# Two-layer decoder trunk: mLSTM, spatial gating, cross-attention and gated feed-forward blocks

A Trainium2 kernel in Tile, and a series of changes to it. Each change is traced through the code, then its result is given.

The kernel runs two layers, each an `ffn`, a `mixer` and a second `ffn`, over 256 tokens held in `h`. Most weights arrive by DMA into `raw` tiles, and `load_split` turns each into a rounded `hi` and a residual `lo`, so that TensorE forms a product from three matmuls accumulated in PSUM. ScalarE and VectorE empty the PSUM tiles, and `boundary` applies the norms, updates `h` and transposes the next block's input. Tags with a fixed number of slots hold the working tiles; in SBUF their pools are `stream` for weights, `act` for large activations, `tmp` and `small` for the rest. Data dependencies, slot releases and the `behind` edges, taken from `hold` and `last`, order the engines.

## The inputs

The reference program's inputs, by name, type and shape:

~~~text
x: float32 [1, 256, 1024]
mem: float32 [1, 256, 1024]
norm_g: float32 [2, 7, 1024]
w_ffn_gu: float32 [2, 2, 1024, 5632]
w_ffn_down: float32 [2, 2, 2816, 1024]
w_in: float32 [2, 1024, 9224]
conv_w: float32 [2, 4, 1024]
conv_b: float32 [2, 1024]
b_i: float32 [2, 4]
b_f: float32 [2, 4]
mlstm_norm_g: float32 [2, 1024]
sgu_ln_g: float32 [2, 1024]
sgu_ln_b: float32 [2, 1024]
sgu_w_s: float32 [2, 4, 128, 128]
sgu_b_s: float32 [2, 4, 128]
w_mkv: float32 [2, 1024, 2048]
w_branch: float32 [2, 3, 1024, 1024]
w_out: float32 [2, 1024, 1024]
~~~

## The kernel

This version passes the check below.

~~~python
from contextlib import ExitStack
import concourse.bass as bass
import concourse.tile as tile
from concourse import mybir
from concourse.masks import make_identity
from concourse._compat import with_exitstack
F32 = mybir.dt.float32
F32R = mybir.dt.float32r
AF = mybir.ActivationFunctionType
ALU = mybir.AluOpType
AX = mybir.AxisListType
P = 128
D = 1024
KT = D // P
S = 256
NT = S // P
DEPTH = 2
NH = 4
DQK = 128
DV = 256
DH = 256
DFF = 2816
FT = DFF // P
EPS = 1e-6
BIG = 1e30
T2 = 8
TAIL = 2
RAW = 4
CONV = 6
FREE = 4
BARE_TAIL = 3
BARE_FREE = 3
C_QK, C_V, C_O, C_I, C_F, C_U, C_SV, C_XQ, C_G = 0, 1024, 2048, 3072, 3076, 3080, 4104, 5128, 6152
@with_exitstack
def decoder_trunk(ctx: ExitStack, tc: tile.TileContext, x, mem, norm_g, w_ffn_gu, w_ffn_down, w_in, conv_w,
                  conv_b, b_i, b_f, mlstm_norm_g, sgu_ln_g, sgu_ln_b, sgu_w_s, sgu_b_s, w_mkv, w_branch,
                  w_out, out):
    nc = tc.nc
    const = ctx.enter_context(tc.tile_pool(name="const", bufs=1))
    stream = ctx.enter_context(tc.tile_pool(name="stream", bufs=4))
    act = ctx.enter_context(tc.tile_pool(name="act", bufs=1))
    tmp = ctx.enter_context(tc.tile_pool(name="tmp", bufs=2))
    small = ctx.enter_context(tc.tile_pool(name="small", bufs=4))
    ps = ctx.enter_context(tc.tile_pool(name="ps", bufs=4, space=bass.MemoryType.PSUM))
    psa = ctx.enter_context(tc.tile_pool(name="psa", bufs=4, space=bass.MemoryType.PSUM))
    h = const.tile([P, NT, D], F32, name="h")
    rowA = tmp.tile([112, P], F32, name="rowA", tag="cv", bufs=3)
    nc.scalar.dma_start(rowA, norm_g.rearrange("l n (k p) -> (l n k) p", p=P))
    for tt in range(NT):
        for q in range(2):
            nc.sync.dma_start(h[:, tt, q * 512:(q + 1) * 512], x[0, tt * P:(tt + 1) * P, q * 512:(q + 1) * 512])
    rowB = tmp.tile([P, P], F32, name="rowB", tag="cv", bufs=3)
    ident = const.tile([P, P], F32, name="ident")
    make_identity(nc, ident)
    upper = const.tile([P, P], F32, name="upper")
    nc.gpsimd.memset(upper, 1.0)
    nc.gpsimd.affine_select(out=upper, in_=upper, compare_op=ALU.is_ge, fill=0.0, base=0, pattern=[[1, P]],
                            channel_multiplier=-1)
    cmask = const.tile([P, S], F32, name="cmask")
    nc.gpsimd.memset(cmask, 0.0)
    nc.gpsimd.affine_select(out=cmask, in_=cmask, compare_op=ALU.is_ge, fill=BIG, base=0, pattern=[[1, S]],
                            channel_multiplier=-1)
    sel = const.tile([NH, NH, P], F32R, name="sel")
    sel_f = tmp.tile([NH, NH, P], F32, name="sel_f", tag="t2", bufs=T2)
    nc.gpsimd.memset(sel_f, 0.0)
    nc.gpsimd.affine_select(out=sel_f, in_=sel_f, compare_op=ALU.not_equal, fill=1.0, base=0,
                            pattern=[[-1, NH], [0, P]], channel_multiplier=1)
    nc.gpsimd.tensor_copy(sel, sel_f)
    ones = const.tile([P, P], F32, name="ones")
    nc.gpsimd.memset(ones, 1.0)
    mhalf = const.tile([P, 1], F32, name="mhalf")
    nc.gpsimd.memset(mhalf, -0.5)
    junk = const.tile([P, 512], mybir.dt.bfloat16, name="junk")
    colA = const.tile([P, 112], F32, name="colA")
    colB = const.tile([P, P], F32, name="colB")
    mgh = const.tile([P, 16], F32, name="mgh")
    def load_consts(src, dst, n):
        pt = ps.tile([P, 512], F32, name="pt", tag="mm")
        nc.tensor.transpose(out=pt[:, :n], in_=src, identity=ident[:n, :n])
        nc.vector.tensor_copy(dst, pt[:, :n])
    def g_col(l, n, k):
        i = (l * 7 + n) * 8 + k
        return colA[:, i:i + 1]
    def b_col(i):
        return colB[:, i:i + 1]
    last = {}
    hold = []
    def behind(*what):
        order = ExitStack()
        for ins in what:
            order.enter_context(tc.issue_after(ins.ins))
        return order
    def load_split(src, a, b):
        raw = stream.tile([P, a, b], F32, name="raw", tag="raw", bufs=RAW)
        last["dma"] = nc.sync.dma_start(raw, src)
        hi = stream.tile([P, a, b], F32R, name="hi", tag="hi", bufs=CONV)
        lo = stream.tile([P, a, b], F32R, name="lo", tag="lo", bufs=CONV)
        with behind(*(hold.pop(0) if hold else [])):
            nc.scalar.copy(hi, raw)
            nc.vector.tensor_tensor(out=lo, in0=raw, in1=hi.bitcast(F32), op=ALU.subtract)
        return hi, lo
    def load_cols(w, c0, n):
        his, los = [], []
        for q in range(2):
            hi, lo = load_rows(w, q * 4 * P, 4, c0, n)
            his += [hi[:, k, :] for k in range(4)]
            los += [lo[:, k, :] for k in range(4)]
        return his, los
    def load_rows(w, r0, k, c0, n):
        return load_split(w[r0:r0 + k * P, c0:c0 + n].rearrange("(k p) c -> p k c", p=P), k, n)
    def rstd_of(src, mul=1.0):
        ss = small.tile([P, 2], F32, name="ss", tag="ss")
        for q in range(2):
            last["act"] = nc.scalar.activation(junk, src[q], AF.Square, scale=1.0 / (32 * mul),
                                               accum_out=ss[:, q:q + 1])
        ms = small.tile([P, 1], F32, name="ms", tag="ms")
        nc.vector.tensor_scalar(out=ms, in0=ss[:, 0:1], scalar1=ss[:, 1:2], scalar2=EPS / (mul * mul),
                                op0=ALU.add, op1=ALU.add)
        rs = small.tile([P, 1], F32, name="rs", tag="rs")
        nc.gpsimd.tensor_tensor(out=rs, in0=ms, in1=mhalf, op=ALU.pow)
        return rs
    def halves(row):
        return [row[:, 0:512], row[:, 512:1024]]
    def scaled_halves(src):
        rs = rstd_of(halves(src))
        xs = []
        for q in halves(src):
            x = tmp.tile([P, 512], F32, name="xs", tag="t2", bufs=T2)
            last["dve"] = nc.vector.tensor_scalar_mul(x, q, rs)
            xs.append(x)
        return xs
    def transpose_in(xs, tt, pts):
        for kt in range(KT):
            nc.tensor.transpose(out=pts[kt // 2][:, kt % 2, tt * P:(tt + 1) * P],
                                in_=xs[kt // 4][:, kt % 4 * P:(kt % 4 + 1) * P], identity=ident)
    def new_pts():
        return [psa.tile([P, 2, S], F32, name="pts", tag="acc") for _ in range(KT // 2)]
    def scaled_split(src, gain, hi, lo):
        last["act"] = nc.scalar.mul(hi, src, gain)
        last["dve"] = nc.vector.scalar_tensor_tensor(out=lo, in0=src, scalar=gain, in1=hi.bitcast(F32), op0=ALU.mult,
                                       op1=ALU.subtract)
    def split(src, hi, lo):
        nc.scalar.copy(hi, src)
        nc.vector.tensor_tensor(out=lo, in0=src, in1=hi.bitcast(F32), op=ALU.subtract)
    def split_x(l, n, pts):
        xh = act.tile([P, KT, S], F32R, name="xh", tag="xh")
        xl = act.tile([P, KT, S], F32R, name="xl", tag="xl")
        for kt in range(KT):
            scaled_split(pts[kt // 2][:, kt % 2, :], g_col(l, n, kt), xh[:, kt, :], xl[:, kt, :])
        return xh, xl
    def product(o, terms):
        n = 3 * len(terms)
        i = 0
        for (ah, al), (bh, bl) in terms:
            for u, v in ((ah, bh), (ah, bl), (al, bh)):
                nc.tensor.matmul(o, u, v, start=(i == 0), stop=(i == n - 1))
                i += 1
    def cols_T(o, wt, c, xt, m=P):
        product(o, [([y[kt][:, c:c + m] for y in wt], [x[:, kt, :] for x in xt]) for kt in range(KT)])
    def pair_T(w, c0, xt):
        wt = load_cols(w, c0, 2 * P)
        o = ps.tile([P, 2, S], F32, name="o", tag="mm")
        for m in range(2):
            cols_T(o[:, m, :], wt, m * P, xt)
        return o
    def rows_mm(o, xt, kt, tt, wt, k, c, first, last):
        (xh, xl), (wh, wl) = xt, wt
        t = slice(tt * P, (tt + 1) * P)
        a, b = xh[:, kt, t], xl[:, kt, t]
        u, v = wh[:, k, c:c + 512], wl[:, k, c:c + 512]
        nc.tensor.matmul(o, a, u, start=first, stop=False)
        nc.tensor.matmul(o, a, v, start=False, stop=False)
        nc.tensor.matmul(o, b, u, start=False, stop=last)
    def group_rows(w, c0, xt, qs=range(4), os_=None):
        os_ = os_ or [ps.tile([P, 512], F32, name="o", tag="mm") for _ in range(NT)]
        for q in qs:
            wt = load_rows(w, q * 2 * P, 2, c0, 512)
            for k in range(2):
                kt = 2 * q + k
                for tt in range(NT):
                    rows_mm(os_[tt], xt, kt, tt, wt, k, 0, kt == 0, kt == KT - 1)
        return os_
    def new_accs():
        return [[psa.tile([P, 512], F32, name="acc", tag="acc") for _ in range(2)] for _ in range(NT)]
    def full_rows(accs, w, n, kts, xs):
        wts = {}
        for tt in range(NT):
            for hf in range(2):
                for kt in kts:
                    if kt not in wts:
                        wts[kt] = load_rows(w, kt * P, 1, 0, D)
                    xt, k = xs(kt)
                    rows_mm(accs[tt][hf], xt, k, tt, wts[kt], 0, hf * 512, kt == 0, kt == n - 1)
    def bcast_row(row, tag, n=D, bufs=1):
        t = tmp.tile([P, n], F32, name="gb", tag=tag, bufs=bufs)
        nc.sync.dma_start(t, row.partition_broadcast(P))
        return t
    def boundary(accs, gb, mul, nxt, fill=(), lead=0):
        pre, ygs = [], []
        for tt in range(NT):
            pre.append(rstd_of(accs[tt], mul))
            ygs.append([])
            for q in range(2):
                t1 = tmp.tile([P, 512], F32, name="t1", tag="t2", bufs=T2)
                nc.vector.tensor_tensor(out=t1, in0=accs[tt][q], in1=gb[:, q * 512:(q + 1) * 512], op=ALU.mult)
                ygs[tt].append(t1)
        squares = last["act"]
        xs, pts = [], []
        for tt in range(NT):
            for q in range(2):
                cs = slice(q * 512, (q + 1) * 512)
                nc.vector.scalar_tensor_tensor(out=h[:, tt, cs], in0=ygs[tt][q], scalar=pre[tt], in1=h[:, tt, cs],
                                               op0=ALU.mult, op1=ALU.add)
                if nxt is None:
                    nc.sync.dma_start(out[0, tt * P:(tt + 1) * P, cs], h[:, tt, cs])
            if nxt is not None:
                with behind(squares):
                    xs.append(scaled_halves(h[:, tt, :]))
                if not lead:
                    pts = pts or new_pts()
                    transpose_in(xs[tt], tt, pts)
        if nxt is None:
            return None
        hold[:] = [[]] * FREE + [[last["act"], last["dve"]]]
        for f in fill[:lead]:
            f()
        if lead:
            pts = new_pts()
            for tt in range(NT):
                transpose_in(xs[tt], tt, pts)
        xt = split_x(*nxt, pts)
        if not lead:
            hold[:] = [[]] * BARE_FREE + [[last["act"], last["dve"]]]
        for f in fill[lead:]:
            f()
        return xt
    def ffn(l, i, xt, nxt, hooks={}, fill=(), lead=0):
        w = w_ffn_gu[l, i]
        accs = None
        hs = {}
        def down(kts):
            full_rows(accs, w_ffn_down[l, i], FT, kts, lambda kt: (hs[kt // 2], kt % 2))
        for j in range(FT // 2):
            pa = pair_T(w, j * 2 * P, xt)
            pb = pair_T(w, DFF + j * 2 * P, xt)
            sa = tmp.tile([P, 2, S], F32, name="sa", tag="t2", bufs=T2)
            nc.scalar.activation(sa, pa, AF.Silu)
            hf = tmp.tile([P, 2, S], F32, name="hf", tag="t2", bufs=T2)
            nc.vector.tensor_tensor(out=hf, in0=sa, in1=pb, op=ALU.mult)
            hh = tmp.tile([P, 2, S], F32R, name="hh", tag="t2", bufs=T2)
            hl = tmp.tile([P, 2, S], F32R, name="hl", tag="t2", bufs=T2)
            split(hf, hh, hl)
            hs[j] = (hh, hl)
            if accs is None:
                accs = new_accs()
            tail = TAIL if nxt is not None else 4
            if 2 * j <= FT - tail and j:
                for k in range(2):
                    down([2 * j - 2 + k])
            if j == 1:
                with behind(last["dma"]):
                    gb = bcast_row(norm_g[l, 4 * i + 1, :], "gb")
            if j in hooks:
                hooks[j]()
        down(list(range(FT - tail, FT)))
        return boundary(accs, gb, 0.5, nxt, fill, lead)
    memT = const.tile([P, KT, S], F32, name="memT")
    mem_xs = []
    def load_mem():
        mrow = act.tile([P, NT, D], F32, name="mrow", tag="qk")
        with behind(last["dma"]):
            nc.sync.dma_start(mrow, mem[0].rearrange("(t p) d -> p t d", p=P))
        nc.sync.dma_start(rowB[0:64, :], conv_w.rearrange("l j (f p) -> (l j f) p", p=P))
        nc.sync.dma_start(rowB[64:80, :], conv_b.rearrange("l (f p) -> (l f) p", p=P))
        nc.sync.dma_start(rowB[80:96, :], mlstm_norm_g.rearrange("l (f p) -> (l f) p", p=P))
        nc.sync.dma_start(rowB[96:112, :], sgu_ln_g.rearrange("l (f p) -> (l f) p", p=P))
        nc.sync.dma_start(rowB[112:128, :], sgu_ln_b.rearrange("l (f p) -> (l f) p", p=P))
        for tt in range(NT):
            mem_xs.append(scaled_halves(mrow[:, tt, :]))
    def transpose_mem():
        for tt in range(NT):
            for k4 in range(KT // 4):
                pt = ps.tile([P, 4, P], F32, name="pt", tag="mm")
                for k in range(4):
                    nc.tensor.transpose(out=pt[:, k, :], in_=mem_xs[tt][k4][:, k * P:(k + 1) * P], identity=ident)
                nc.vector.tensor_copy(memT[:, 4 * k4:4 * k4 + 4, tt * P:(tt + 1) * P], pt)
        load_consts(rowB, colB, P)
        nc.vector.tensor_scalar_mul(mgh, colB[:, 80:96], 0.5)
    kv = {}
    def kv_parts(l):
        def start():
            mh = act.tile([P, KT, S], F32R, name="mh", tag="qk")
            ml = act.tile([P, KT, S], F32R, name="ml", tag="vm")
            for kt in range(KT):
                scaled_split(memT[:, kt, :], g_col(l, 6, kt), mh[:, kt, :], ml[:, kt, :])
            kv[l] = ((mh, ml), [act.tile([P, KT, S], F32R, name="kT", tag=t) for t in ("kT", "ymh")],
                     [act.tile([P, NT, D], F32R, name="vx", tag=t) for t in ("vx", "yml")])
        def k_part(c):
            mt, kT, vx = kv[l]
            o = pair_T(w_mkv[l], c * 2 * P, mt)
            split(o, kT[0][:, 2 * c:2 * c + 2, :], kT[1][:, 2 * c:2 * c + 2, :])
        os_ = {}
        def v_quarter(c, q):
            mt, kT, vx = kv[l]
            os_[c] = group_rows(w_mkv[l], D + c * 512, mt, (q,), os_.get(c))
            if q == 3:
                for tt, o in enumerate(os_[c]):
                    split(o, vx[0][:, tt, c * 512:(c + 1) * 512], vx[1][:, tt, c * 512:(c + 1) * 512])
        return start, ([lambda c=c: k_part(c) for c in range(4)] +
                       [lambda c=c, q=q: v_quarter(c, q) for c in range(2) for q in range(4)])
    def mixer(l, xt, nxt, start=None, fill=(), lead=0):
        gb = bcast_row(norm_g[l, 3, :], "gb")
        w = w_in[l]
        wif = tmp.tile([P, KT, 36], F32, name="wif", tag="t2", bufs=T2)
        nc.gpsimd.memset(wif, 0.0)
        nc.sync.dma_start(wif[:, :, 0:4], w[:, C_F:C_F + 4].rearrange("(k p) c -> p k c", p=P))
        nc.sync.dma_start(wif[:, :, 32:36], w[:, C_I:C_I + 4].rearrange("(k p) c -> p k c", p=P))
        bif = tmp.tile([36, 2], F32, name="bif", tag="bif", bufs=1)
        nc.sync.dma_start(bif[0:4, 0:1], b_f[l, :].unsqueeze(1))
        nc.sync.dma_start(bif[32:36, 0:1], b_i[l, :].unsqueeze(1))
        wifh = tmp.tile([P, KT, 36], F32R, name="wifh", tag="wifh", bufs=1)
        wifl = tmp.tile([P, KT, 36], F32R, name="wifl", tag="wifl", bufs=1)
        split(wif, wifh, wifl)
        bs = bcast_row(sgu_b_s[l].rearrange("g t -> (g t)"), "bs", 512).rearrange("p (g t) -> p g t", g=4)
        ws = tmp.tile([P, 4, P], F32, name="ws", tag="t2", bufs=T2)
        nc.sync.dma_start(ws, sgu_w_s[l].rearrange("g t s -> t g s"))
        wsp = ps.tile([P, 4, P], F32, name="wsp", tag="mm")
        for g in range(4):
            nc.tensor.transpose(out=wsp[:, g, :], in_=ws[:, g, :], identity=ident)
        wsT = tmp.tile([P, 4, P], F32, name="wsT", tag="wsT", bufs=1)
        for g in range(4):
            nc.vector.tensor_tensor(out=wsT[:, g, :], in0=wsp[:, g, :], in1=upper, op=ALU.mult)
        yx = (act.tile([P, KT, S], F32R, name="yxh", tag="yxh"), act.tile([P, KT, S], F32R, name="yxl", tag="yxl"))
        sc = DH ** -0.5
        _, kT, vx = kv[l]
        def scores(hd, qx):
            so_ = psa.tile([P, NT, S], F32, name="so_", tag="acc")
            for tt in range(NT):
                product(so_[:, tt, :], [([x[:, k, tt * P:(tt + 1) * P] for x in qx], [y[:, 2 * hd + k, :] for y in kT])
                                        for k in range(2)])
            nmx = small.tile([P, NT], F32, name="nmx", tag="nmx")
            nc.vector.tensor_reduce(out=nmx, in_=so_, axis=AX.X, op=ALU.max)
            nc.vector.tensor_scalar_mul(nmx, nmx, -sc)
            sm = small.tile([P, NT], F32, name="sm", tag="sm")
            pr = tmp.tile([P, NT, S], F32, name="pr", tag="t2", bufs=T2)
            for tt in range(NT):
                nc.scalar.activation(pr[:, tt, :], so_[:, tt, :], AF.Exp, bias=nmx[:, tt:tt + 1], scale=sc,
                                     accum_out=sm[:, tt:tt + 1])
            nc.vector.reciprocal(sm, sm)
            return pr, sm
        def probs_T(pr, sm):
            pt = psa.tile([P, 2, S], F32, name="pt", tag="acc")
            for tt in range(NT):
                nc.vector.tensor_scalar_mul(pr[:, tt, :], pr[:, tt, :], sm[:, tt:tt + 1])
                for k in range(2):
                    nc.tensor.transpose(out=pt[:, k, tt * P:(tt + 1) * P], in_=pr[:, tt, k * P:(k + 1) * P],
                                        identity=ident)
            pT = [tmp.tile([P, 2, S], F32R, name="pT", tag="t2", bufs=T2) for _ in range(2)]
            split(pt, *pT)
            return pT
        def attend(hd, pT):
            o = psa.tile([P, 2, S], F32, name="o", tag="acc")
            for m in range(2):
                f = 2 * hd + m
                product(o[:, m, :], [([x[:, k, f * P:(f + 1) * P] for x in vx], [y[:, k, :] for y in pT])
                                     for k in range(2)])
            sl = slice(2 * hd, 2 * hd + 2)
            split(o, yx[0][:, sl, :], yx[1][:, sl, :])
        vm = act.tile([P, NT, NH, DV + 1], F32, name="vm", tag="vm")
        nc.gpsimd.memset(vm[:, :, :, DV:DV + 1], 1.0)
        def proj_v(c):
            for tt, o in enumerate(group_rows(w, C_V + c * 512, xt)):
                nc.scalar.copy(vm[:, tt, 2 * c:2 * c + 2, 0:DV], o.rearrange("p (a b) -> p a b", a=2))
        def proj_xq(c):
            qx = [tmp.tile([P, 2, S], F32R, name="qx", tag="t2", bufs=T2) for _ in range(2)]
            split(pair_T(w, C_XQ + c * 2 * P, xt), *qx)
            return qx
        def scan(pad, in0, in1, op0, op):
            za, zb = (tmp.tile([NH, P + S], F32, name="z", tag=f"z{q}", bufs=1) for q in range(2))
            nc.gpsimd.memset(za[:, 0:P], pad)
            nc.gpsimd.memset(zb[:, 0:P], pad)
            nc.vector.tensor_tensor(out=za[:, P:], in0=in0, in1=in1, op=op0)
            d = 1
            while d < S:
                nc.vector.tensor_tensor(out=zb[:, P:], in0=za[:, P:], in1=za[:, P - d:P + S - d], op=op)
                za, zb, d = zb, za, 2 * d
            return za[:, P:]
        qx0 = proj_xq(0)
        qx1 = proj_xq(1)
        rwp = ps.tile([P, 512], F32, name="rwp", tag="mm")
        nc.tensor.matmul(rwp, ones, wsT.rearrange("p g t -> p (g t)"), start=True, stop=True)
        rw = tmp.tile([P, 4, P], F32, name="rw", tag="rw", bufs=1)
        nc.scalar.copy(rw, rwp.rearrange("p (g t) -> p g t", g=4))
        zif = ps.tile([P, 512], F32, name="zif", tag="mm")
        cols_T(zif[:36, :S], ([wifh[:, k, :] for k in range(KT)], [wifl[:, k, :] for k in range(KT)]), 0, xt, 36)
        zi = tmp.tile([NH, S], F32, name="zi", tag="zi", bufs=1)
        nc.scalar.activation(zi, zif[32:36, :S], AF.Identity, bias=bif[32:36, 0:1])
        fa = tmp.tile([NH, S], F32, name="fa", tag="fa", bufs=1)
        nc.scalar.activation(fa, zif[0:4, :S], AF.Abs, bias=bif[0:4, 0:1])
        fm = tmp.tile([NH, S], F32, name="fm", tag="fm", bufs=1)
        nc.vector.tensor_scalar(out=fm, in0=zif[0:4, :S], scalar1=bif[0:4, 0:1], scalar2=0.0, op0=ALU.add,
                                op1=ALU.min)
        nc.scalar.activation(fa, fa, AF.Exp, scale=-1.0)
        nc.scalar.activation(fa, fa, AF.Ln, bias=1.0)
        s0 = scores(0, qx0)
        qx2 = proj_xq(2)
        s1 = scores(1, qx1)
        cf = tmp.tile([NH, S], F32, name="cf", tag="cf", bufs=1)
        nc.vector.tensor_copy(cf, scan(0.0, fm, fa, ALU.subtract, ALU.add))
        qx3 = proj_xq(3)
        p0 = probs_T(*s0)
        s2 = scores(2, qx2)
        cc = tmp.tile([NH, S], F32, name="cc", tag="fa", bufs=1)
        nc.vector.tensor_tensor(out=cc, in0=zi, in1=cf, op=ALU.subtract)
        cm = scan(-BIG, zi, cf, ALU.subtract, ALU.max)
        cms = [tmp.tile([NH, S], F32R, name="cms", tag=("zi", "cm")[q], bufs=1) for q in range(2)]
        split(cm, *cms)
        em = tmp.tile([NH, S], F32, name="em", tag="fm", bufs=1)
        nc.vector.tensor_tensor(out=em, in0=cf, in1=cm, op=ALU.add)
        proj_v(0)
        attend(0, p0)
        p1 = probs_T(*s1)
        s3 = scores(3, qx3)
        ptc = ps.tile([P, NT, 2, NH], F32, name="ptc", tag="mm")
        for tt in range(NT):
            nc.tensor.transpose(out=ptc[:, tt, 0, :], in_=cc[:, tt * P:(tt + 1) * P], identity=ident[:NH, :NH])
            nc.tensor.transpose(out=ptc[:, tt, 1, :], in_=em[:, tt * P:(tt + 1) * P], identity=ident[:NH, :NH])
        ccT = tmp.tile([P, NT, NH], F32, name="ccT", tag="ccT", bufs=1)
        nc.vector.tensor_copy(ccT, ptc[:, :, 0, :])
        emT = tmp.tile([P, NT, NH], F32, name="emT", tag="emT", bufs=1)
        nc.scalar.activation(emT, ptc[:, :, 1, :], AF.Exp, scale=-1.0)
        proj_v(1)
        attend(1, p1)
        p2 = probs_T(*s2)
        qk = act.tile([P, KT, S], F32, name="qk", tag="qk")
        for c in range(4):
            o = pair_T(w, C_QK + c * 2 * P, xt)
            if c == 0:
                attend(2, p2)
                p3 = probs_T(*s3)
            if c == 1:
                attend(3, p3)
            for m in range(2):
                f = 2 * c + m
                cv = tmp.tile([P, S], F32, name="cv", tag="cv", bufs=3)
                nc.vector.tensor_scalar(out=cv, in0=o[:, m, :], scalar1=b_col((l * 4 + 3) * 8 + f),
                                        scalar2=b_col(64 + l * 8 + f), op0=ALU.mult, op1=ALU.add)
                for d in range(1, 4):
                    nc.vector.scalar_tensor_tensor(
                        out=cv[:, d:], in0=o[:, m, :S - d], scalar=b_col((l * 4 + 3 - d) * 8 + f),
                        in1=cv[:, d:], op0=ALU.mult, op1=ALU.add)
                nc.scalar.activation(qk[:, f, :], cv, AF.Silu)
        mg = act.tile([P, KT, S], F32, name="mg", tag="kT")
        def gate(b, c):
            gt = tmp.tile([P, 2, S], F32, name="gt", tag="t2", bufs=T2)
            nc.scalar.activation(gt, pair_T(w, C_G + b * D + c * 2 * P, xt), AF.Tanh, scale=0.5)
            return gt
        def branch(i, b, y, c, gt, mt=None):
            sl = slice(2 * c, 2 * c + 2)
            o = pair_T(w_branch[l, b], c * 2 * P, y)
            if i == 0:
                nc.vector.scalar_tensor_tensor(out=mg[:, sl, :], in0=gt, scalar=1.0, in1=o, op0=ALU.add,
                                               op1=ALU.mult)
                return
            nc.vector.scalar_tensor_tensor(out=gt, in0=gt, scalar=1.0, in1=o, op0=ALU.add, op1=ALU.mult)
            nc.vector.tensor_tensor(out=mg[:, sl, :], in0=mg[:, sl, :], in1=gt, op=ALU.add)
            if mt is not None:
                nc.scalar.mul(mt[0][:, sl, :], mg[:, sl, :], 0.5)
                nc.vector.scalar_tensor_tensor(out=mt[1][:, sl, :], in0=mg[:, sl, :], scalar=0.5,
                                               in1=mt[0][:, sl, :].bitcast(F32), op0=ALU.mult, op1=ALU.subtract)
        ym = (act.tile([P, KT, S], F32R, name="ymh", tag="ymh"), act.tile([P, KT, S], F32R, name="yml", tag="yml"))
        def out_gate(hd):
            so = tmp.tile([P, 2, S], F32, name="so", tag="t2", bufs=T2)
            nc.scalar.activation(so, pair_T(w, C_O + hd * 2 * P, xt), AF.Tanh, scale=0.5)
            for m in range(2):
                nc.vector.tensor_scalar(out=so[:, m, :], in0=so[:, m, :], scalar1=1.0,
                                        scalar2=mgh[:, l * 8 + 2 * hd + m:l * 8 + 2 * hd + m + 1], op0=ALU.add,
                                        op1=ALU.mult)
            return so
        def decayed(hd):
            st = psa.tile([P, 512], F32, name="st", tag="acc")
            mb = psa.tile([P, 512], F32, name="mb", tag="acc")
            kk, qq = qk[:, 4 + hd, :], qk[:, hd, :]
            nc.tensor.matmul(st[:, 0:S], kk[:, 0:P], qq, start=True, stop=True)
            nc.tensor.matmul(st[:, S:S + P], kk[:, P:S], qq[:, P:S], start=True, stop=True)
            for q in range(2):
                nc.tensor.matmul(mb[:, :S], sel[:, hd, :], cms[q], start=(q == 0), stop=(q == 1))
            dd = tmp.tile([P, S + P], F32, name="dd", tag="t2", bufs=T2)
            nc.vector.scalar_tensor_tensor(out=dd[:, 0:S], in0=mb[:, 0:S], scalar=ccT[:, 0, hd:hd + 1],
                                           in1=cmask, op0=ALU.subtract, op1=ALU.max)
            nc.vector.scalar_tensor_tensor(out=dd[:, S:], in0=mb[:, P:S], scalar=ccT[:, 1, hd:hd + 1],
                                           in1=cmask[:, 0:P], op0=ALU.subtract, op1=ALU.max)
            nc.scalar.activation(dd, dd, AF.Exp, scale=-1.0)
            sd = tmp.tile([P, S + P], F32, name="sd", tag="t2", bufs=T2)
            nc.vector.scalar_tensor_tensor(out=sd, in0=st[:, 0:S + P], scalar=DQK ** -0.5, in1=dd, op0=ALU.mult,
                                           op1=ALU.mult)
            return sd
        def retrieve(hd, sd):
            nums = [psa.tile([P, 512], F32, name="num", tag="acc") for _ in range(NT)]
            yr = [tmp.tile([P, DV], F32, name="yr", tag="cv", bufs=3) for tt in range(NT)]
            nc.tensor.matmul(nums[0][:, 0:DV + 1], sd[:, 0:P], vm[:, 0, hd, :], start=True, stop=True)
            nc.tensor.matmul(nums[1][:, 0:DV + 1], sd[:, P:S], vm[:, 0, hd, :], start=True, stop=False)
            nc.tensor.matmul(nums[1][:, 0:DV + 1], sd[:, S:S + P], vm[:, 1, hd, :], start=False, stop=True)
            for tt in range(NT):
                num = nums[tt]
                bst = small.tile([P, 6], F32, name="bst", tag="bst")
                nc.vector.bn_stats(bst, num[:, 0:DV])
                mv = small.tile([P, 2], F32, name="mv", tag="mv")
                nc.vector.bn_aggr(mv, bst)
                dn = small.tile([P, 2], F32, name="dn", tag="dn")
                nc.vector.tensor_scalar(out=dn[:, 0:1], in0=num[:, DV:DV + 1], scalar1=-1.0,
                                        scalar2=emT[:, tt, hd:hd + 1], op0=ALU.mult, op1=ALU.max)
                nc.vector.tensor_tensor(out=dn[:, 1:2], in0=num[:, DV:DV + 1], in1=dn[:, 0:1], op=ALU.max)
                rd = small.tile([P, 1], F32, name="rd", tag="rd")
                nc.vector.reciprocal(rd, dn[:, 1:2])
                vv = small.tile([P, 1], F32, name="vv", tag="vv")
                nc.vector.scalar_tensor_tensor(out=vv, in0=mv[:, 1:2], scalar=rd, in1=rd, op0=ALU.mult,
                                               op1=ALU.mult)
                nc.vector.tensor_scalar_add(vv, vv, EPS)
                rs = small.tile([P, 1], F32, name="rs", tag="rs")
                nc.gpsimd.tensor_tensor(out=rs, in0=vv, in1=mhalf, op=ALU.pow)
                nc.vector.tensor_tensor(out=rs, in0=rs, in1=rd, op=ALU.mult)
                nc.vector.tensor_scalar(out=yr[tt], in0=num[:, 0:DV], scalar1=mv[:, 0:1], scalar2=rs,
                                        op0=ALU.subtract, op1=ALU.mult)
            return yr
        def gated(hd, yr, so):
            pt = psa.tile([P, 2, S], F32, name="pt", tag="acc")
            for tt in range(NT):
                for k in range(2):
                    nc.tensor.transpose(out=pt[:, k, tt * P:(tt + 1) * P], in_=yr[tt][:, k * P:(k + 1) * P],
                                        identity=ident)
            yf = tmp.tile([P, 2, S], F32, name="yf", tag="t2", bufs=T2)
            nc.vector.tensor_tensor(out=yf, in0=pt, in1=so, op=ALU.mult)
            split(yf, ym[0][:, 2 * hd:2 * hd + 2, :], ym[1][:, 2 * hd:2 * hd + 2, :])
        for c in range(4):
            gt = gate(2, c)
            sd = decayed(c)
            branch(0, 2, yx, c, gt)
            yr = retrieve(c, sd)
            so = out_gate(c)
            gated(c, yr, so)
        vn = act.tile([P, NT, D], F32, name="vn", tag="vx")
        ys = (act.tile([P, KT, S], F32R, name="ysh", tag="qk"), act.tile([P, KT, S], F32R, name="ysl", tag="vm"))
        for c in range(2):
            for tt, o in enumerate(group_rows(w, C_SV + c * 512, xt)):
                nc.scalar.activation(vn[:, tt, c * 512:(c + 1) * 512], o, AF.Gelu_apprx_tanh)
        def sgu_norm(c):
            for tt in range(NT):
                mv4 = small.tile([P, 2, 2], F32, name="mv4", tag="mv4")
                for j in range(2):
                    g = 2 * c + j
                    bst = small.tile([P, 6], F32, name="bst", tag="bst")
                    nc.vector.bn_stats(bst, vn[:, tt, g * 256:(g + 1) * 256])
                    nc.vector.bn_aggr(mv4[:, j, :], bst)
                r4 = small.tile([P, 2], F32, name="r4", tag="r4")
                nc.vector.tensor_scalar_add(r4, mv4[:, :, 1], EPS)
                nc.gpsimd.tensor_tensor(out=r4, in0=r4, in1=mhalf.to_broadcast([P, 2]), op=ALU.pow)
                for j in range(2):
                    gs = slice((2 * c + j) * 256, (2 * c + j + 1) * 256)
                    nc.vector.tensor_scalar(out=vn[:, tt, gs], in0=vn[:, tt, gs], scalar1=mv4[:, j, 0:1],
                                            scalar2=r4[:, j:j + 1], op0=ALU.subtract, op1=ALU.mult)
        def sgu(g):
            uT = tmp.tile([P, 2, S], F32, name="uT", tag="t2", bufs=T2)
            nc.scalar.activation(uT, pair_T(w, C_U + g * 2 * P, xt), AF.Gelu_apprx_tanh)
            mx = psa.tile([P, 2, NT, P], F32, name="mx", tag="acc")
            rb = tmp.tile([P, 2, P], F32, name="rb", tag="cv", bufs=3)
            for m in range(2):
                f = 2 * g + m
                for c in range(NT):
                    nc.tensor.matmul(mx[:, m, c, :], vn[:, c, f * P:(f + 1) * P], wsT[:, g, :], start=True,
                                     stop=True)
            yf = tmp.tile([P, 2, S], F32, name="yf", tag="t2", bufs=T2)
            for m in range(2):
                f = 2 * g + m
                nc.vector.scalar_tensor_tensor(out=rb[:, m, :], in0=rw[:, g, :], scalar=b_col(112 + l * 8 + f),
                                               in1=bs[:, g, :], op0=ALU.mult, op1=ALU.add)
                nc.vector.scalar_tensor_tensor(
                    out=yf[:, m, :].rearrange("p (c t) -> p c t", c=NT), in0=mx[:, m], scalar=b_col(96 + l * 8 + f),
                    in1=rb[:, m:m + 1, :].to_broadcast([P, NT, P]), op0=ALU.mult, op1=ALU.add)
            sl = slice(2 * g, 2 * g + 2)
            nc.vector.tensor_tensor(out=yf, in0=yf, in1=uT, op=ALU.mult)
            split(yf, ys[0][:, sl, :], ys[1][:, sl, :])
        sgu_norm(0)
        sgu_norm(1)
        for c in range(4):
            branch(1, 0, ym, c, gate(0, c))
            sgu(c)
        mt = (act.tile([P, KT, S], F32R, name="mth", tag="yxh"), act.tile([P, KT, S], F32R, name="mtl", tag="yxl"))
        for c in range(4):
            branch(2, 1, ys, c, gate(1, c), mt)
        if start:
            start()
        accs = new_accs()
        tail = TAIL if fill else BARE_TAIL
        for kt in range(KT - tail):
            full_rows(accs, w_out[l], KT, [kt], lambda kt: (mt, kt))
        full_rows(accs, w_out[l], KT, list(range(KT - tail, KT)), lambda kt: (mt, kt))
        return boundary(accs, gb, 1.0, nxt, fill, lead)
    start0, kv0 = kv_parts(0)
    start1, kv1 = kv_parts(1)
    pts = new_pts()
    xs = scaled_halves(h[:, 0, :])
    transpose_in(xs, 0, pts)
    with behind(last["dve"]):
        xs = scaled_halves(h[:, 1, :])
    first = last["dve"]
    transpose_in(xs, 1, pts)
    load_consts(rowA, colA, 112)
    xt = split_x(0, 0, pts)
    hold[:] = [[first], [], [last["act"], last["dve"]]]
    xt = ffn(0, 0, xt, (0, 2), {2: load_mem, 4: transpose_mem, 6: start0}, kv0, 3)
    xt = mixer(0, xt, (0, 4), start1, kv1[:3], 2)
    xt = ffn(0, 1, xt, (1, 0), {}, kv1[3:8], 3)
    xt = ffn(1, 0, xt, (1, 2), {}, kv1[8:], 3)
    xt = mixer(1, xt, (1, 4))
    ffn(1, 1, xt, None)
_INS = ["x", "mem", "norm_g", "w_ffn_gu", "w_ffn_down", "w_in", "conv_w", "conv_b", "b_i", "b_f", "mlstm_norm_g",
        "sgu_ln_g", "sgu_ln_b", "sgu_w_s", "sgu_b_s", "w_mkv", "w_branch", "w_out"]
_OUTS = [((1, 256, 1024), "float32")]
def kernel(**inputs):
    import numpy as _np
    import concourse.bacc as _bacc
    import concourse.tile as _tile
    from concourse import mybir as _mybir
    from concourse.bass_utils import run_bass_kernel_spmd as _run
    nc = _bacc.Bacc("TRN2", target_bir_lowering=False, num_devices=1)
    arrays, args = {}, []
    for name in _INS:
        a = _np.ascontiguousarray(inputs[name])
        arrays[f"in_{name}_dram"] = a
        args.append(nc.dram_tensor(f"in_{name}_dram", a.shape, _mybir.dt.from_np(a.dtype), kind="ExternalInput").ap())
    for i, (shape, dtype) in enumerate(_OUTS):
        dt = _mybir.dt.from_np(_np.dtype(dtype))
        args.append(nc.dram_tensor(f"out_{i}_dram", shape, dt, kind="ExternalOutput").ap())
    with _tile.TileContext(nc) as tc:
        decoder_trunk(tc, *args)
    r = _run(nc, [arrays], core_ids=[0])
    return r.results[0]["out_0_dram"]
~~~

## The check

Each version is built for the chip and then run in the instruction-level simulator with its race detector on. The run must end, and the outputs must be finite and agree with the reference within bounds. A version can fail by a data race (a PSUM bank conflict among them), a semaphore race, a deadlock, NaN or inf, wrong values, a read of memory that it has not written, or a refusal by the build. The simulator fills memory that was never written with NaN and refuses most reads of bytes that still belong to an earlier tile. Tile gives a tile its slot at its first write; tiles of one tag take their slots in the order in which the code first writes them, while other ready work may be reordered; a deadlock over slots is found when the kernel is built.

## Change 1, to the kernel above

~~~diff
--- before.py
+++ after.py
@@ -23,13 +23,11 @@
 FT = DFF // P
 EPS = 1e-6
 BIG = 1e30
-T2 = 8
+T2 = 9
 TAIL = 2
-RAW = 4
+RAW = 3
 CONV = 6
 FREE = 4
-BARE_TAIL = 3
-BARE_FREE = 3
 C_QK, C_V, C_O, C_I, C_F, C_U, C_SV, C_XQ, C_G = 0, 1024, 2048, 3072, 3076, 3080, 4104, 5128, 6152
 @with_exitstack
 def decoder_trunk(ctx: ExitStack, tc: tile.TileContext, x, mem, norm_g, w_ffn_gu, w_ffn_down, w_in, conv_w,
@@ -44,12 +42,12 @@
     ps = ctx.enter_context(tc.tile_pool(name="ps", bufs=4, space=bass.MemoryType.PSUM))
     psa = ctx.enter_context(tc.tile_pool(name="psa", bufs=4, space=bass.MemoryType.PSUM))
     h = const.tile([P, NT, D], F32, name="h")
-    rowA = tmp.tile([112, P], F32, name="rowA", tag="cv", bufs=3)
+    rowA = tmp.tile([112, P], F32, name="rowA", tag="rowA", bufs=1)
     nc.scalar.dma_start(rowA, norm_g.rearrange("l n (k p) -> (l n k) p", p=P))
     for tt in range(NT):
         for q in range(2):
             nc.sync.dma_start(h[:, tt, q * 512:(q + 1) * 512], x[0, tt * P:(tt + 1) * P, q * 512:(q + 1) * 512])
-    rowB = tmp.tile([P, P], F32, name="rowB", tag="cv", bufs=3)
+    rowB = tmp.tile([P, P], F32, name="rowB", tag="rowB", bufs=1)
     ident = const.tile([P, P], F32, name="ident")
     make_identity(nc, ident)
     upper = const.tile([P, P], F32, name="upper")
@@ -230,7 +228,7 @@
                 transpose_in(xs[tt], tt, pts)
         xt = split_x(*nxt, pts)
         if not lead:
-            hold[:] = [[]] * BARE_FREE + [[last["act"], last["dve"]]]
+            hold[:] = [[]] * FREE + [[last["act"], last["dve"]]]
         for f in fill[lead:]:
             f()
         return xt
@@ -413,7 +411,7 @@
         cc = tmp.tile([NH, S], F32, name="cc", tag="fa", bufs=1)
         nc.vector.tensor_tensor(out=cc, in0=zi, in1=cf, op=ALU.subtract)
         cm = scan(-BIG, zi, cf, ALU.subtract, ALU.max)
-        cms = [tmp.tile([NH, S], F32R, name="cms", tag=("zi", "cm")[q], bufs=1) for q in range(2)]
+        cms = [tmp.tile([NH, S], F32R, name="cms", tag=f"cm{q}", bufs=1) for q in range(2)]
         split(cm, *cms)
         em = tmp.tile([NH, S], F32, name="em", tag="fm", bufs=1)
         nc.vector.tensor_tensor(out=em, in0=cf, in1=cm, op=ALU.add)
@@ -591,10 +589,9 @@
         if start:
             start()
         accs = new_accs()
-        tail = TAIL if fill else BARE_TAIL
-        for kt in range(KT - tail):
+        for kt in range(KT - TAIL):
             full_rows(accs, w_out[l], KT, [kt], lambda kt: (mt, kt))
-        full_rows(accs, w_out[l], KT, list(range(KT - tail, KT)), lambda kt: (mt, kt))
+        full_rows(accs, w_out[l], KT, list(range(KT - TAIL, KT)), lambda kt: (mt, kt))
         return boundary(accs, gb, 1.0, nxt, fill, lead)
     start0, kv0 = kv_parts(0)
     start1, kv1 = kv_parts(1)
~~~

The change gives `t2` nine slots and `raw` three, moves `rowA`, `rowB` and both `cms` tiles to tags of their own, and uses `FREE` and `TAIL` where `BARE_FREE` and `BARE_TAIL` stood. Two things are to be checked: whether the `raw` loads with three slots and the new `hold` list leave an order without deadlock, and whether all pools together still fit in a partition of SBUF.

`load_split` first writes a `raw` tile with `nc.sync.dma_start(raw, src)` and reads it only in `nc.scalar.copy(hi, raw)` and the subtraction into `lo`, both in the same call. These readers wait for that DMA, for one of six `hi` or `lo` slots, and for what `hold` names. `full_rows` keeps at most four pairs alive, in the last `ffn`. The changed `hold` line runs only in `mixer(1, xt, (1, 4))`, where `lead` is 0 and `nxt` is set. It puts the fifth following load behind the last `scaled_split`, which is earlier code and reads `pts`, never `raw`. Every wait of a `raw` reader therefore leads back to earlier work, and the fourth load gets its slot.

In bytes per partition, `t2` gains 2,048 and `raw` loses 4,096. `rowA` and `rowB` add 512 each, and `cm0` and `cm1` in place of `cm` add 1,024. `cv` stays at three slots of 1,024. `tmp` becomes 44,384 and `stream` 61,440, together 105,824, exactly the sum in the kernel above, so the pools fit.

Verdict: it passes the check.

Result: the version passed the check.

## Change 2, on top of change 1

~~~diff
--- before.py
+++ after.py
@@ -167,8 +167,8 @@
         a, b = xh[:, kt, t], xl[:, kt, t]
         u, v = wh[:, k, c:c + 512], wl[:, k, c:c + 512]
         nc.tensor.matmul(o, a, u, start=first, stop=False)
-        nc.tensor.matmul(o, a, v, start=False, stop=False)
-        nc.tensor.matmul(o, b, u, start=False, stop=last)
+        nc.tensor.matmul(o, b, u, start=False, stop=False)
+        nc.tensor.matmul(o, a, v, start=False, stop=last)
     def group_rows(w, c0, xt, qs=range(4), os_=None):
         os_ = os_ or [ps.tile([P, 512], F32, name="o", tag="mm") for _ in range(NT)]
         for q in qs:
~~~

The change swaps the second and third matmuls in `rows_mm`, so that `b` times `u` now precedes `a` times `v`, which takes `stop=last`. Two things are to be checked: whether each accumulation group into `o` still opens with its only `start` and closes on its last matmul, and whether the `hi` and `lo` tiles behind `u` and `v` keep their slots until their last read.

Each `o` given to `rows_mm` is a `[P, 512]` F32 tile of 2,048 bytes, one PSUM bank. `group_rows` runs `kt` from 0 to 7, in one call or over the four calls of `v_quarter`, which is 24 matmuls per tile. `full_rows` issues 24 per accumulator in `mixer` and 66 in `ffn`. `start=first` still stands on `a` times `u` and is true only at `kt == 0`; `stop=last` is now on `a` times `v`, the third matmul, true only at `kt == KT - 1` or `kt == n - 1`. The Trainium skill's page "PSUM — Partial Sum Buffer" states that a first matmul clears the written-bits of its bank and that later ones add where the bit is set. Each group opens once, in its own bank, and closes on its last matmul.

`u` lies in a `hi` tile and `v` in a `lo` tile, with `CONV = 6` slots each. `group_rows` uses up one load before the next. `full_rows` loads one, two or, in the last `ffn`, four pairs and finishes reading them inside the call. Each tile's release waits for all those reads, and the sixth later load follows them in the code, so both tiles stay intact and no circle arises.

Verdict: it passes the check.

Result: the version passed the check.

## Change 3, on top of change 2

~~~diff
--- before.py
+++ after.py
@@ -23,11 +23,13 @@
 FT = DFF // P
 EPS = 1e-6
 BIG = 1e30
-T2 = 9
+T2 = 8
 TAIL = 2
-RAW = 3
+RAW = 4
 CONV = 6
 FREE = 4
+BARE_TAIL = 3
+BARE_FREE = 3
 C_QK, C_V, C_O, C_I, C_F, C_U, C_SV, C_XQ, C_G = 0, 1024, 2048, 3072, 3076, 3080, 4104, 5128, 6152
 @with_exitstack
 def decoder_trunk(ctx: ExitStack, tc: tile.TileContext, x, mem, norm_g, w_ffn_gu, w_ffn_down, w_in, conv_w,
~~~

The change sets `T2` back to eight and `RAW` back to four, and defines `BARE_TAIL` and `BARE_FREE` again without using them. Two things are to be checked: whether eight `t2` slots cover the tiles that are live together in `mixer`, `ffn` and `boundary`, and whether the pools, with `rowA`, `rowB`, `cm0` and `cm1` in their own tags, fit in a partition of SBUF.

`boundary` holds four `t1` tiles and four `xs` tiles of `t2`. `mixer` peaks at eight when `pT` joins `qx2`, `qx3` and two `pr` tiles. In `ffn`, with four `mem_xs` tiles waiting, `hl` may have to wait for the previous `hh` and `hl`; the `down` matmuls that release them need no new `t2` tile. Eight slots close no circle.

In bytes per partition, `const` takes 23,072, `stream` takes 16 slots of 4,096, or 65,536, `act` takes 81,952, and `small` takes twelve tags of four 32-byte slots, or 1,536. In `tmp`, `t2` takes 16,384, `cv` 3,072, `gb` 4,096, `bs`, `wsT` and `rw` 6,144, `z0` and `z1` 3,072, and `wifh` and `wifl` 2,304. The tags `zi`, `fa`, `fm`, `cf`, `cm0` and `cm1` take 6,144, `rowA` and `rowB` 1,024, and three small tags 96. That is 42,336.

The Trainium skill's page "SBUF — State Buffer" gives about 208 KiB usable, 212,992 bytes. The other four pools take 172,096, so all five need 214,432, more than there is, and the build stops.

Verdict: the build refuses it.

Result: the version was refused by the build.

~~~text
ValueError: Not enough space for pool "tmp" with 41.34375 kb per partition, max_allocated=0 in MemoryType.SB. There was 41.28125 kb per partition left
  Pool allocated at kernel.py:42
  line 635, in kernel: decoder_trunk(tc, *args)
~~~

## Change 4, on top of change 2

~~~diff
--- before.py
+++ after.py
@@ -411,7 +411,7 @@
         cc = tmp.tile([NH, S], F32, name="cc", tag="fa", bufs=1)
         nc.vector.tensor_tensor(out=cc, in0=zi, in1=cf, op=ALU.subtract)
         cm = scan(-BIG, zi, cf, ALU.subtract, ALU.max)
-        cms = [tmp.tile([NH, S], F32R, name="cms", tag=f"cm{q}", bufs=1) for q in range(2)]
+        cms = [tmp.tile([NH, S], F32R, name="cms", tag=("zi", "cm")[q], bufs=1) for q in range(2)]
         split(cm, *cms)
         em = tmp.tile([NH, S], F32, name="em", tag="fm", bufs=1)
         nc.vector.tensor_tensor(out=em, in0=cf, in1=cm, op=ALU.add)
~~~

The change puts the two `cms` tiles in the tags `zi` and `cm`, in place of `cm0` and `cm1`, so the first shares its single slot with `zi`. Two things are to be checked: whether every read of `zi` precedes the first write of `cms[0]` without a circular wait, and whether `cms[0]` stays intact until the last `decayed` call has read it.

`zi` is read twice: by the subtraction into `cc`, and by the first `tensor_tensor` of `scan(-BIG, zi, cf, ALU.subtract, ALU.max)`. Both stand before `split(cm, *cms)`, whose `nc.scalar.copy` is the first write of `cms[0]`. That copy needs `cm`, hence the finished scan, and the release of `zi` by the `cc` subtraction. The subtraction needs `cf` and the slot of `fa`, which the scan that produced `cf` has already read. Neither reader of `zi` waits for `cms`, so there is no circle. Both tiles are `[NH, S]` with 4-byte elements, 1,024 bytes.

`cms[0]` is read by the subtraction into `cms[1]` and by one matmul into `mb` in each of the four `decayed` calls. The next tile of tag `zi` is the `zi` of `mixer(1, xt, (1, 4))`, and its activation must wait for those reads. They stand in `mixer(0, ...)` and need nothing from layer 1. `cms[0]` stays intact through `decayed(3)`. In `tmp`, `cm0` and `cm1` give way to `cm`, 1,024 bytes fewer than in the version it starts from.

Verdict: it passes the check.

Result: the version passed the check.

## Change 5, to the kernel above

~~~diff
--- before.py
+++ after.py
@@ -413,7 +413,7 @@
         cc = tmp.tile([NH, S], F32, name="cc", tag="fa", bufs=1)
         nc.vector.tensor_tensor(out=cc, in0=zi, in1=cf, op=ALU.subtract)
         cm = scan(-BIG, zi, cf, ALU.subtract, ALU.max)
-        cms = [tmp.tile([NH, S], F32R, name="cms", tag=("zi", "cm")[q], bufs=1) for q in range(2)]
+        cms = [tmp.tile([NH, S], F32R, name="cms", tag=f"cm{q}", bufs=1) for q in range(2)]
         split(cm, *cms)
         em = tmp.tile([NH, S], F32, name="em", tag="fm", bufs=1)
         nc.vector.tensor_tensor(out=em, in0=cf, in1=cm, op=ALU.add)
~~~

The change gives the two `cms` tiles the tags `cm0` and `cm1`, so the first no longer shares the slot of `zi`. Two things are to be checked: whether both `cms` tiles hold their values until the last matmul into `mb` in `decayed` has read them, and whether the pools with one more `[NH, S]` slot in `tmp` fit in a partition of SBUF.

`split(cm, *cms)` writes `cms[0]` and `cms[1]`, each now in a single slot of its own. Their last readers are the matmuls `nc.tensor.matmul(mb[:, :S], sel[:, hd, :], cms[q], ...)`, two in each of four `decayed` calls. The next tiles of `cm0` and `cm1` come from `mixer(1, xt, (1, 4))` and take the slots only after these reads. The values hold.

In bytes per partition, `const` takes 23,072, `stream` 65,536 and `act` 81,952. In `tmp`, `t2` takes 16,384, `cv` 3,072, `gb` 4,096, `bs`, `wsT` and `rw` 6,144, `z0` and `z1` 3,072, and `wifh` and `wifl` 2,304. The six tags `zi`, `fa`, `fm`, `cf`, `cm0` and `cm1` take 6,144, and `bif`, `ccT` and `emT` 96. That is 41,312, and the four pools reach 211,872.

The Trainium skill's page "SBUF — State Buffer" gives about 208 KiB usable, which leaves about 1,000. `small`, the last pool, has twelve tags of four 32-byte slots, 1,536 bytes. It finds no room, and the build refuses the kernel.

Verdict: the build refuses it.

Result: the version was refused by the build.

~~~text
ValueError: Not enough space for pool "small" with 1.5 kb per partition, max_allocated=0 in MemoryType.SB. There was 0.9375 kb per partition left
  Pool allocated at kernel.py:43
  line 636, in kernel: decoder_trunk(tc, *args)
~~~
